# A change to a kernel

A Trainium2 kernel in raw Bass. Each change is traced through the code before it is run; then its result is given, and at the end why.

## The inputs

From the reference program:

~~~python
D_MODEL = 1024
BATCH = 1
SEQ = 256
DEPTH = 2
GRID_W = 64
CTX_LEN = 256
N_MIXERS = 2
N_ATTN_LAYERS = (DEPTH + 1) // 2
N_HGRN_LAYERS = DEPTH // 2
EPS = 1e-6
HEAD_DIM = 64
N_HEADS = D_MODEL // HEAD_DIM
N_KV_HEADS = 4
GROUP = N_HEADS // N_KV_HEADS
WINDOW = 128
BLOCK = 128
ROPE_THETA = 10000.0
ATTN_IN_W = (N_HEADS + 2 * N_KV_HEADS) * HEAD_DIM
HG_EXPAND = 128
HG_HEADS = D_MODEL // HG_EXPAND
HG_DK = HG_EXPAND
HG_DV = D_MODEL // HG_HEADS
HG_DF = HG_HEADS * HG_DK
HG_CHUNK = 32
HG_SPLITS = [HG_DF, 2 * HG_DF, 3 * HG_DF, 3 * HG_DF + D_MODEL]
HG_IN_W = 3 * HG_DF + 2 * D_MODEL
D_FF = 2816
CONV_W = 3
DEPTH_2 = 1
DIL_GROUPS = ((128, 1), (512, 4), (2048, 16))
DIL_HEADS = 4
DIL_WIDTH = len(DIL_GROUPS) * DIL_HEADS * HEAD_DIM
DIL_OUT = DIL_HEADS * HEAD_DIM
SWA_Q_HEADS = 16
SWA_KV_HEADS = 2
SWA_REP = SWA_Q_HEADS // SWA_KV_HEADS
SWA_WINDOW = 128
SWA_Q_WIDTH = SWA_Q_HEADS * HEAD_DIM
SWA_KV_WIDTH = SWA_KV_HEADS * HEAD_DIM
ATTN_BLOCK = 128
TOP_K = 4
def setup_inputs(seed=0):
    out = dict(first_inputs(seed))
    for name, value in second_inputs(seed + 1).items():
        if name != "x":
            out[name + "_2"] = value
    return out
def setup_inputs(seed=0):
    import zlib
    import numpy as np
    out = dict(_drawn_inputs(seed))
    spreads = {}
    factors = {'attn_q_gain': 8.0,
     'attn_k_gain': 6.031,
     'attn_sink': 8.0,
     'ffn_conv_b': 3.255,
     'sinks_2': 4.396,
     'b_gate_2': 8.0,
     'b_up_2': 8.0,
     'b_down_2': 6.51,
     'ln2_b_2': 2.842,
     'hgrn_o_gain': 2.685,
     'hgrn_lb_logits': 2.745,
     'router_b_2': 3.153}
    for name, (base, spread) in spreads.items():
        noise = np.random.default_rng([zlib.crc32(name.encode()), seed]).standard_normal(out[name].shape)
        drawn = base * np.exp(spread * noise) if base else spread * noise
        out[name] = __import__('jax').numpy.asarray(drawn.astype(out[name].dtype))
    for name, factor in factors.items():
        out[name] = (out[name] * factor).astype(out[name].dtype)
    return out
~~~

## The kernel

This version passes the check below. Parts that the changes do not touch are left out, as marked.

~~~python
from contextlib import ExitStack
import numpy as np
import concourse.bass as bass
from concourse import mybir
ALU = mybir.AluOpType
ACT = mybir.ActivationFunctionType
AX = mybir.AxisListType.X
F32 = mybir.dt.float32
F32R = mybir.dt.float32r
I32 = mybir.dt.int32
U8 = mybir.dt.uint8
P = 128
D = 1024
KC = D // P
SEQ, CTX = 256, 256
TOK = SEQ + CTX
NT, XT = TOK // P, SEQ // P
HD = 64
FF = 2816
FC = FF // P
# ... lines 21 to 26 stand in the diff
RING = 3
PASSES = -(-SEQ // SLOTS)
ITEMS = E * (PASSES - 1)
# ... lines 30 to 32 left out
def _lay():
    at = 0
    for name, n in (("ident", 128), ("cos", 64), ("sin", 64), ("sel2", 2), ("selb", 256), ("before", 128),
# ... lines 36 to 46 left out
def slopes():
    h = np.arange(1, 29, dtype=np.float32)
    return [float(v) for v in np.exp2(np.float32(-8.0) * h / np.float32(28))]
# ... lines 50 to 52 left out
    return np.repeat(scale.reshape(14, 2), HD, axis=1).T.astype(np.float32)
def constants():
    c = np.zeros((P, NCONST), np.float32)
    def put(name, v):
        at, n = CONST[name]
        c[:, at:at + n] = np.asarray(v, np.float32).reshape(-1, n) if np.ndim(v) else v
    p = np.arange(P)
    put("ident", np.eye(P))
    inv = (np.float32(10000.0) ** (-np.arange(16, dtype=np.float32) / np.float32(16))).astype(np.float32)
    t = np.arange(SEQ)
    ang = np.stack([(t // 64).astype(np.float32)[:, None] * inv, (t % 64).astype(np.float32)[:, None] * inv], 1)
    for name, f in (("cos", np.cos), ("sin", np.sin)):
        put(name, f(ang.astype(np.float32)).reshape(2, P, 32).transpose(1, 0, 2).reshape(P, 64))
    m = np.zeros((P, 2, 512), np.float32)
    for i in range(2):
        m[:, i, :SEQ] = np.where(np.abs((i * P + p)[:, None] - np.arange(SEQ)) <= 128, 0.0, -1e30)
    put("mask0", m.reshape(P, 1024))
    diff = P + p[:, None] - np.arange(SEQ)
    far = np.float32(1e33)
    d = np.stack([np.where((diff >= 0) & (diff <= lim) & (diff % dil == 0), diff, far)
                  for lim, dil in ((127, 1), (128, 1), (512, 4), (2048, 16))], 1)
    put("diff", -d.reshape(P, 1024))
    q, v = p % 32, np.arange(2)
    put("sel2", (q[:, None] == v).astype(np.float32))
    put("selb", np.repeat((q[:, None] == v).astype(np.float32), P, axis=1))
    put("before", (p[:, None] < p).astype(np.float32))
    put("slot", np.tile(np.arange(SLOTS, dtype=np.float32), (P, 2)))
    put("ones", np.ones((P, P)))
# ... lines 81 to 91 stand in the diff
        def sb(name, shape, dt=F32):
            return ctx.enter_context(nc.sbuf_tensor(name, shape, dt))
        def sem(name):
            return ctx.enter_context(nc.semaphore(name))
        PS = [ctx.enter_context(nc.psum_tensor(f"bank{i}", [P, 512], F32)) for i in range(BANKS)]
        ring_at = -(-nc.sbuf_base // 32) * 32
        ring = sb("ring", [P, RING, UNIT])
        arena_at = -(-nc.sbuf_base // 32) * 32
        arena = sb("arena", [P, 80 * 256])
        xr_at = -(-nc.sbuf_base // 32) * 32
        xr = sb("xr", [P, NT, D])
        hT_at = -(-nc.sbuf_base // 32) * 32
        hT = sb("hT", [P, KC, TOK])
        gb_at = -(-nc.sbuf_base // 32) * 32
        gb = sb("gb", [P, 4, D])
        modp_at = -(-nc.sbuf_base // 32) * 32
        modp = sb("modp", [P, 2, 512])
        xn_at = -(-nc.sbuf_base // 32) * 32
        xn = sb("xn", [P, 2, D])
        spare_at = -(-nc.sbuf_base // 32) * 32
        last_sums = sb("last_sums", [P, 4, TOK])
        rope_at = -(-nc.sbuf_base // 32) * 32
# ... lines 114 to 121 stand in the diff
        modT = sb("modT", [P, 2, 48, 2])
        coef = sb("coef", [P, 2, 2, KC, 2])
        stat = sb("stat", [P, 256])
        last_e = sb("last_e", [P, 4, SEQ])
# ... lines 126 to 134 left out
        ident = C("ident")
        def region(at, *shape):
            n = int(np.prod(shape))
            assert at + n <= 80 * 256, (at, n)
            v = arena[:, at:at + n]
            if len(shape) == 1:
                return v
            names = "abcd"[:len(shape)]
            return v.rearrange(f"p ({' '.join(names)}) -> p {' '.join(names)}",
                               **{k: s for k, s in zip(names, shape)})
        v0 = region(0, NT, NKV * HD)
# ... lines 146 to 168 left out
        hw_high = [high_low("hw_high0", [P, KC, 256], arena_at + 4 * (10240 + 2 * KC * TOK)),
                   high_low("hw_high1", [P, KC, 256], xn_at)]
        hw_first = high_low("hw_first", [P, KC, 256], spare_at)
        hw_low = high_low("hw_low", [P, RING, KC, 512], ring_at)
# ... lines 173 to 179 left out
        qx_high = high_low("qx_high", [P, KC, TOK], arena_at + 4 * 7168)
        qx_low = high_low("qx_low", [P, KC, TOK], hT_at)
        qw_high = [high_low(f"qw_high{j}", [P, KC, 256], arena_at + 4 * (11264 + 2048 * j)) for j in range(3)]
        Q_BLOCKS = (2, 0, 1)
        Q_HALVES = [(("qkv", b), z) for b in Q_BLOCKS for z in range(2)]
        o_high = high_low("o_high", [P, KC, TOK], arena_at + 4 * 11264)
        o_low = high_low("o_low", [P, KC, TOK], hT_at)
        wo_high = [high_low("wo_high0", [P, KC, 256], arena_at + 4 * 17408),
                   high_low("wo_high1", [P, KC, 256], spare_at),
                   high_low("wo_high2", [P, KC, 256], arena_at + 4 * 7168),
                   high_low("wo_high3", [P, KC, 256], arena_at + 4 * 9216)]
        WO_HALVES = [(("wo0", b), z) for b in range(2) for z in range(2)]
        diag = rope[:, :, :, :, :].rearrange("p w i t c -> p (w i t c)").rearrange("p (t c) -> p t c", t=NT)
# ... lines 193 to 199 stand in the diff
        w2_first = [high_low("w2_first0", [P, KC, 256], gb_at + 4 * 2 * D),
                    high_low("w2_first1", [P, KC, 256], spare_at)]
        w2_ring = [high_low(f"w2_high{j}", [P, KC, 256], arena_at + 4 * (14336 + 2048 * j)) for j in range(3)]
# ... lines 203 to 206 left out
        pa_high = high_low("pa_high", [P, 2, D], arena_at + 4 * (14336 + 2048 * (PA % 3)))
        wo2_high = [high_low(f"wo2_high{j}", [P, KC, 256], arena_at + 4 * at)
                    for j, at in enumerate((0, 2048, 4096, 12288))]
        keys_low = high_low("keys_low", [P, KC, 256], arena_at + 4 * 11520)
        values_high = high_low("values_high", [P, KC, P], modp_at)
        oA_high = high_low("oA_high", [P, 2, SEQ], rope_at)
        oA_low = high_low("oA_low", [P, 2, SEQ], const_at + -(-4 * CONST["mask0"][0] // 32) * 32)
        oB_high = high_low("oB_high", [P, KC, SEQ], xr_at + 4 * XT * D)
        oB_low = high_low("oB_low", [P, KC, SEQ], spare_at)
        m_high = high_low("m_high", [P, KC, SEQ], arena_at + 4 * 9472)
        m_low = high_low("m_low", [P, KC, SEQ], arena_at + 4 * 7424)
        rq = region(0, HG, SEQ)
        rv = region(2048, NT, D)
        rg = region(6144, XT, D)
        rk = region(8192, 4, TOK)
# ... lines 222 to 228 stand in the diff
        ro = region(17920, XT, D)
        aT = region(0, 6, SEQ)
# ... lines 231 to 237 left out
        wide_p = nc.alloc_sbuf_tensor_at("wide_p", [P, 2, 6 * SEQ], F32, offset=modp_at)
        P2 = [wide_p[:, 0, :], wide_p[:, 1, :], region(11520, 6 * SEQ)]
        PT2 = region(13056, 2, 512)
        junk = last_sums[:, 0:2, :].rearrange("p a b -> p (a b)")
        freed_w = nc.alloc_sbuf_tensor_at("freed_w", [P, 2, UNIT], F32, offset=xr_at + 4 * XT * D)
        assert hT_at == xr_at + 4 * NT * D and gb_at == hT_at + 4 * KC * TOK and UNIT * 2 == XT * D + KC * TOK + 2 * D
        moe_unit = [(ring[:, 1, :], ring[:, 2, :]), (region(0, UNIT), region(UNIT, UNIT)),
                    (ring[:, 0, :], region(2 * UNIT, UNIT)), (freed_w[:, 0, :], freed_w[:, 1, :])]
        M0 = (6 - RING) * UNIT
# ... lines 247 to 278 left out
        NL = len(LEVELS)
        group, reader, nth = {}, [], []
        seen = {"act": 0, "dve": 0}
        def add(key, who):
            assert key not in group, key
            group[key] = len(reader)
            reader.append(who)
            seen[who] += 1
            nth.append(seen[who])
# ... lines 288 to 297 left out
        def col_unit(key, w, lo, n=512):
# ... lines 299 to 322 left out
        ALL, XS = range(NT), range(XT)
# ... lines 324 to 371 left out
        def out2(u):
            tok = slice(u[1] * P, (u[1] + 1) * P)
# ... lines 374 to 380 left out
        rks = {(0, 0): rk, (0, 1): heads4(gb[:, 2:4, :].rearrange("p a b -> p (a b)")),
# ... lines 382 to 391 left out
        QL = [rQ, xn[:, 1, :].rearrange("p (h t) -> p h t", h=4)]
        last_q = C("mask0").rearrange("p (h t) -> p h t", h=4)
        KL = [rK, modp[:, :, :].rearrange("p a b -> p (a b)").rearrange("p (h t) -> p h t", h=4)]
# ... lines 395 to 454 left out
        for key in [("hq", 0), *HG_UNITS]:
# ... lines 456 to 462 left out
                    plan_pair("h1", 1)
                add(("hq", 4 * b + i) if name == "hq" else (*key, i), "act")
# ... lines 465 to 481 stand in the diff
        for b in range(2):
            col_unit(("wo1", b), a["hgrn_w_out"][0], b * 512)
# ... lines 484 to 528 left out
        for key in unit_no:
# ... lines 530 to 558 left out
        for key, n in unit_no.items():
# ... lines 560 to 570 left out
        for n, (key, pieces) in enumerate(zip(names, units)):
# ... lines 572 to 587 left out
        unit_landed = [sem(f"unit_landed{i}") for i in range(RING)]
        units_used = sem("units_used")
        psum_ready = sem("psum_ready")
# ... lines 591 to 603 left out
        SEM = {"psum_ready": psum_ready, "units_used": units_used, "w_low": w_low_v}
        freed = {"act": sem("freed_by_act"), "dve": sem("freed_by_dve")}
# ... lines 606 to 617 left out
            sem("squares_ready"), sem("squares_used"), sem("keys_doubled"), sem("queries_turned"),
            sem("context_queries_ready"))
# ... lines 620 to 625 stand in the diff
        max_ready, p_ready, sum_ready, pt_ready = sem("max_ready"), sem("p_ready"), sem("sum_ready"), sem("pt_ready")
        o_ready = sem("o_ready")
        state_k, kdec_ready, diff_ready, exp_ready, qk_scaled = (
            sem("gate_logs"), sem("kdec_ready"), sem("diff_ready"), sem("exp_ready"), sem("qk_scaled"))
        last_exp, last_scaled = sem("last_exp"), sem("last_scaled")
# ... lines 631 to 654 left out
        def helpers(eng, own, name):
            count, got, last = {}, {}, [-1]
            def do(ins, s=own, n=1):
                count[s.name] = count.get(s.name, 0) + n
                ins.then_inc(s, n)
                eng.wait_ge(s, count[s.name])
# ... lines 661 to 663 left out
            def await_next(s, n=1):
                got[s.name] = got.get(s.name, 0) + n
                eng.wait_ge(s, got[s.name])
            def take(key):
                g = group[key]
                assert reader[g] == name and g > last[0], key
                last[0] = g
                eng.wait_ge(psum_ready, g + 1)
                return PS[g % BANKS]
            def pe_past(key):
                eng.wait_ge(psum_ready, group[key] + 1)
            return do, signal, await_next, take, pe_past
# ... lines 676 to 688 left out
        def first_experts(sp):
# ... lines 690 to 695 left out
            sp.wait_ge(psum_ready, group[("wo2", 0, 1)] + 1)
            expert_half(sp, "w_up_2", 0, 1, 0, up_landed[0])
            sp.wait_ge(psum_ready, group[("wo2", 1, 1)] + 1)
            expert_half(sp, "w_up_2", 0, 1, 1, up_landed[0])
            expert_weights(sp, "w_down_2", 0, 2, down_landed[0])
            sp.wait_ge(psum_ready, group[("route",)] + 1)
# ... lines 702 to 733 left out
        def moe_sync(sp):
            sp.wait_ge(psum_ready, group[("pb", 3)] + 1)
# ... lines 736 to 757 left out
        def _(pool):
            def log_differences(d, b, n):
                h = LEVELS[n] if n < NL else P
                ref = h - 1 if d == 0 else h
                v = rbs[d, b][:, :, 0:SEQ].rearrange("p i (n c) -> p i n c", c=2 * h)
                o = EL[n % 2].rearrange("p i (n c) -> p i n c", c=2 * h)
# ... lines 764 to 770 stand in the diff
                        continue
                    if n == 0 and scan:
                        pool.wait_ge(qk_scaled, (NL + 1) * (scan - 1) + NL - 2)
                    elif scan or n > 1:
                        pool.wait_ge(qk_scaled, (NL + 1) * scan + n - 1)
# ... lines 776 to 781 left out
        def _(sp):
# ... lines 783 to 792 left out
            def level_masks():
                sp.dma_start(mask_in, a["masks"]).then_inc(masks_landed, 16)
# ... lines 795 to 799 left out
            early = {1: (constants,), 6: (score_masks, level_masks), 7: (gate_biases,)}
            sp.dma_start(cols[:, :], a["cols"]).then_inc(cols_landed, 16)
            tokens()
            for n, pieces in enumerate(units):
# ... lines 804 to 809 left out
                if n == unit_no[("w2", 4)]:
                    sp.wait_ge(psum_ready, group[("first2", 1, 1)] + 1)
                    for i, name in enumerate(("ln1_g_2", "ln1_b_2", "ln2_g_2", "ln2_b_2")):
                        sp.dma_start(gb[:, i, :], a[name][0].partition_broadcast(P)).then_inc(ln_landed, 16)
                if n == unit_no[("wo2", 1)]:
                    sp.wait_ge(psum_ready, group[("pa", 3)] + 1)
# ... lines 816 to 825 left out
        def _(pe):
            got = {}
            def await_next(s, n=1):
                got[s.name] = got.get(s.name, 0) + n
                pe.wait_ge(s, got[s.name])
            def bank(key):
                g = group[key]
                if g >= BANKS:
                    pe.wait_ge(freed[reader[g - BANKS]], nth[g - BANKS])
                return PS[g % BANKS]
            closed = [0]
            def close(ins, key):
                assert group[key] == closed[0], (key, group[key], closed[0])
                closed[0] += 1
                ins.then_inc(psum_ready, 1)
# ... lines 841 to 850 left out
            def mm(o, l, r, start, stop):
                return pe.matmul(o, l, r, start=start, stop=stop)
# ... lines 853 to 910 left out
            def ffn(l, T):
# ... lines 912 to 914 left out
                for j in range(FC // 2):
                    for i in range(2):
                        w = w_split[i]
                        for g, (name, low) in enumerate((("gate", w_low), ("val", w_low_v))):
# ... lines 919 to 922 left out
                            for n, (k, part, x) in enumerate(parts):
                                if j == 0 and i == 0 and g == 0 and n % 6 == 0:
                                    pe.wait_ge(x_low, x_before + 2 * T - 4 + k // 2 + 1)
# ... lines 926 to 931 left out
                def down(u, t, h):
                    n, s = min(4, FC - 4 * u), slot_of[unit_no["down", l, u]]
                    ps = bank(("down", l, t, h))
                    for i in range(n):
                        k = 4 * u + i
                        tok, col = slice(t * P, (t + 1) * P), slice(h * 512, (h + 1) * 512)
# ... lines 938 to 1029 left out
            def scores(t, g):
                tok = slice(t * P, (t + 1) * P)
# ... lines 1032 to 1077 left out
            for j, (key, z) in enumerate(HALVES):
# ... lines 1079 to 1086 left out
                if key[0] in ("hq", "hf"):
                    for i in range(2):
                        g, T = (("hq", 4 * key[1] + 2 * z + i), SEQ) if key[0] == "hq" else ((*key, 2 * z + i), TOK)
                        ps = bank(g)
                        for n, (k, wt, x) in enumerate(parts):
                            if j == 0 and i == 0 and n % 6 == 0:
                                pe.wait_ge(hx_low_ready, n // 6 + 1)
                            m = mm(ps[:, 0:T], wt[:, k, i * P:(i + 1) * P], x[:, k, 0:T], n == 0,
                                   n == len(parts) - 1)
                        close(m, g)
                else:
                    for t in (ALL if key[0] == "hv" else XS):
                        ps = bank((*key, t))
                        for n, (k, wt, x) in enumerate(parts):
                            m = mm(ps[:, 256 * z:256 * z + 256], x[:, k, t * P:(t + 1) * P], wt[:, k, :], n == 0,
                                   n == len(parts) - 1)
                        if z:
                            close(m, (*key, t))
# ... lines 1105 to 1108 left out
            def turn_keys(d, b, i):
                ps = bank(("kt", d, b, i))
                for t in range(2):
                    m = pe.transpose(ps[:, t * P:(t + 1) * P], kdec(d, b)[:, i, t * P:(t + 1) * P], ident)
                close(m, ("kt", d, b, i))
            def context_state(d, b, i):
                await_next(kd_turned)
                ps = bank(("st", d, b, i))
                h = 4 * b + i
# ... lines 1118 to 1160 stand in the diff
                    ps = bank(("turn", "o1", t, h))
                    for i in range(4):
                        m = pe.transpose(ps[:, i * P:(i + 1) * P], ro[:, t, (4 * h + i) * P:(4 * h + i + 1) * P], ident)
                    close(m, ("turn", "o1", t, h))
# ... lines 1165 to 1172 left out
            def in2_block(j, i, ps, chunks=range(KC)):
                hi, lo = high2(j), hw_low[:, unit(("w2", j // 2)), :, 256 * (j % 2):256 * (j % 2) + 256]
                parts = [(k, *p) for k in chunks for p in ((hi, x2_high), (hi, x2_low), (lo, x2_high))]
                for n, (k, wt, x) in enumerate(parts):
# ... lines 1177 to 1179 left out
            def in2_values(j, ps):
                hi, lo = high2(j), hw_low[:, unit(("w2", j // 2)), :, 256 * (j % 2):256 * (j % 2) + 256]
                parts = [(k, *p) for k in range(KC) for p in ((hi, x2_high), (hi, x2_low), (lo, x2_high))]
                for t in XS:
                    for i, (k, wt, x) in enumerate(parts):
# ... lines 1185 to 1223 left out
            def scores2(u):
                kind, t, w = u
                n, tok = keys2(u), slice(t * P, (t + 1) * P)
# ... lines 1227 to 1346 left out
            pe.wait_ge(freed["dve"], nth[-1])
# ... lines 1348 to 1467 left out
        def _(act):
            do, signal, await_next, take, pe_past = helpers(act, act_step, "act")
# ... lines 1470 to 1484 left out
            def split_pair(tag, v, l, i, high, high_sem, low_sem):
                tok = slice(v * SEQ, (v + 1) * SEQ)
                for q in range(4):
                    n = lows[low_sem.name] = lows.get(low_sem.name, -1) + 1
                    if q % 2 == 0:
# ... lines 1490 to 1492 left out
                        for c in range(2):
                            k, cut = 2 * q + c, slice(c * SEQ, (c + 1) * SEQ)
# ... lines 1495 to 1584 left out
            for t in ALL:
                v = 0 if t < XT else 1
                tok = slice(t * P, (t + 1) * P)
# ... lines 1588 to 1699 left out
            def take_half(j):
# ... lines 1701 to 1707 left out
                elif z:
                    for t in (ALL if key[0] == "hv" else XS):
                        ps = take((*key, t))
                        cut = (slice(None), t, slice(key[1] * 512, (key[1] + 1) * 512))
# ... lines 1712 to 1743 left out
            def take_keys(d, b, i):
                ps = take(("kt", d, b, i))
# ... lines 1746 to 1748 left out
            def take_state(d, b, i):
                ps = take(("st", d, b, i))
                do(act.activation(rS[:, i, :], ps[:, 0:P], ACT.Copy), F)
            def take_level(d, b, n):
                if n == NL:
                    ps = take(("lev", d, b, n, 0))
                    do(act.activation(rC[:, :, :], ps[:, :].rearrange("p (i c) -> p i c", i=4), ACT.Copy), F)
                    return
# ... lines 1757 to 1766 stand in the diff
                act.wait_ge(freed["dve"], nth[group["ro", 1, b, t]])
                for i in range(4 * b, 4 * b + 4):
                    do(act.activation(diag[:, t, :], ro[:, t, i * P:(i + 1) * P], ACT.Square,
                                      accum_out=stat[:, t * 8 + i:t * 8 + i + 1]))
            def wo1_part(j):
                (key, z) = WO1_HALVES[j]
                s, count = landed[unit_no[key]]
                act.wait_ge(unit_landed[s], count)
                do(act.activation(wo1_high[j][:, :, :], ring_col(s, 256 * z, 256), ACT.Copy), wo1_high_ready)
            def take_readout(d, b):
# ... lines 1777 to 1782 stand in the diff
                for b in range(2):
                    for n in range(NL + 1):
                        h = LEVELS[n] if n < NL else P
                        if (d, b) == (1, 1):
                            if n in (1, 2):
                                head_squares(0, n - 1)
# ... lines 1789 to 1795 stand in the diff
                            await_next(diff_ready)
                            back, seen_half = late_early(EL[n % 2], h, d)
                            do(act.activation(back, back, ACT.Exp))
# ... lines 1799 to 1812 stand in the diff
                            take_keys(d, b, n - 1)
                        if after(d, b) and n == 5:
# ... lines 1815 to 1820 stand in the diff
            head_roots(0)
            for t in XS:
                head_squares(1, t)
            head_roots(1)
            for h in range(2):
                for t in XS:
                    pe_past(("turn", "o1", t, h))
                    do(act.activation(o1_high[:, 4 * h:4 * h + 4, t * P:(t + 1) * P],
                                      PS[group["turn", "o1", t, h] % BANKS][:, :].rearrange("p (k q) -> p k q", k=4),
# ... lines 1830 to 2025 left out
        def _(dve):
            do, signal, await_next, take, pe_past = helpers(dve, dve_step, "dve")
# ... lines 2028 to 2033 left out
            def split_pair(tag, v, l, i, high, low, high_sem, low_sem):
                tok = slice(v * SEQ, (v + 1) * SEQ)
                for half in range(2):
                    q = 2 * half + 1
                    ps = take(("pair", tag, v, q))
                    for c in range(2):
                        k, cut = 2 * q + c, slice(c * SEQ, (c + 1) * SEQ)
# ... lines 2041 to 2043 left out
                    for q in (2 * half, 2 * half + 1):
                        await_next(high_sem)
                        cut = (slice(None), slice(2 * q, 2 * q + 2), tok)
# ... lines 2047 to 2190 left out
            for t in ALL:
                v = 0 if t < XT else 1
                tok = slice(t * P, (t + 1) * P)
# ... lines 2194 to 2224 left out
            for t in ALL:
# ... lines 2226 to 2239 left out
                by_head = ps.rearrange("p (g c) -> p g c", c=HD)
                double = kd[:, t, :].rearrange("p (g z c) -> p g z c", g=NKV, z=2)
                for z in range(2):
                    do(TT(double[:, :, z, :], by_head, st.unsqueeze(2).broadcast_to((P, NKV, HD)), ALU.mult),
# ... lines 2244 to 2247 left out
            for b in range(2):
                for t in ALL:
                    st = stat[:, t * NH + 8 * b:t * NH + 8 * b + 8]
                    if t < XT:
                        ps = take(("q", b, t))
                        o = xn[:, 0, t * 512:(t + 1) * 512]
                        if b:
                            pe_past(("qt", 0, t))
# ... lines 2256 to 2261 left out
                if b == 0:
                    q_half_low(5)
# ... lines 2264 to 2269 stand in the diff
            def out_low(j):
                (key, z) = WO_HALVES[j]
# ... lines 2272 to 2275 left out
            for i in range(STEPS):
                if i < len(ATT0):
                    t, g = ATT0[i]
                    st = stat[:, 64 + 24 * (i % 3):88 + 24 * (i % 3)]
                    for r in range(4):
                        if t < XT:
                            ps, mask = take(("score", t, g, r))[:, :], C("mask0", t * 512, TOK)
                        else:
                            key = ("score", t, g, r // 2)
                            ps = take(key) if r % 2 == 0 else PS[group[key] % BANKS]
# ... lines 2286 to 2305 left out
                if i > 1:
                    t, g = ATT0[i - 2]
                    cut = (slice(None), slice(2 * g, 2 * g + 2), slice(t * P, (t + 1) * P))
# ... lines 2309 to 2364 left out
            for t in XS:
                v = rg[:, t, :].rearrange("p (h c) -> p h c", h=HG)
                do(TT(v, v, ROW("og").unsqueeze(1).broadcast_to((P, HG, P)), ALU.mult))
            pe_past(unit_end[HG_UNITS[-1]])
            def decay_keys(d, b):
                await_next(kexp_ready)
                do(TT(kdec(d, b), kdec(d, b), rks[d, b][:, :, SEQ:TOK], ALU.mult), kdec_ready)
            for v, h, unused in ((QL[0], LEVELS[0], 1), (QL[1], LEVELS[1], 1), (KL[0], LEVELS[0], 0)):
                do(dve.memset(late_early(v, h, 0)[unused], 0.0))
            decay_keys(0, 0)
            def add_readout(d, b):
                for t in XS:
                    ps = take(("ro", d, b, t))
                    o = ro[:, t, b * 512:(b + 1) * 512]
                    do(TT(o, o, ps[:, :], ALU.add), F)
            ended = None
            for d in range(2):
                for b in range(2):
                    kx, qx = rks[d, b][:, :, 0:SEQ], rq[:, 4 * b:4 * b + 4, :]
                    def scale(n):
# ... lines 2385 to 2393 stand in the diff
                                   op1=ALU.mult), qk_scaled)
                            return
# ... lines 2396 to 2415 stand in the diff
                                pe_past(("ro", *ended, 1))
# ... lines 2417 to 2422 stand in the diff
                await_next(head_std)
                v = stat[:, 0:16].rearrange("p (t h) -> p t h", t=2)[:, :, 4 * b:4 * b + 4]
                do(dve.reciprocal(v, v))
                for t in XS:
                    o = ro[:, t, b * 512:(b + 1) * 512]
                    by_head = o.rearrange("p (h c) -> p h c", h=4)
                    do(TT(by_head, by_head, stat[:, t * 8 + 4 * b:t * 8 + 4 * b + 4].unsqueeze(2).broadcast_to((P, 4, P)),
# ... lines 2430 to 2440 left out
            for h in range(2):
                for t in XS:
                    cut = (slice(None), slice(4 * h, 4 * h + 4), slice(t * P, (t + 1) * P))
                    ps = take(("turn", "o1", t, h))[:, :].rearrange("p (k q) -> p k q", k=4)
                    await_next(o1_high_ready)
                    do(TT(o1_low[cut], ps, o1_high[cut].bitcast(F32), ALU.subtract), F)
# ... lines 2447 to 2473 left out
            def split_x2(t, h):
                cut = (slice(None), slice(4 * h, 4 * h + 4), slice(t * P, (t + 1) * P))
# ... lines 2476 to 2551 left out
            def merged_low(q):
                cut = (slice(None), slice(2 * q, 2 * q + 2), slice(None))
# ... lines 2554 to 2576 left out
            def mix(t, h, ps, *then):
                cut = (slice(None), t, slice(h * 512, (h + 1) * 512))
# ... lines 2579 to 2585 left out
            def ln_scale(t, g, after):
# ... lines 2587 to 2589 left out
                for h in range(2):
                    cut = slice(h * 512, (h + 1) * 512)
# ... lines 2592 to 2727 left out
def _rows(inputs):
# ... lines 2729 to 2739 left out
    const, masks = constants()
# ... lines 2741 to 2758 left out
~~~

## The check

Each version is built for the chip and then run in the instruction-level simulator with its race detector on. The run must end, and the outputs must be finite and agree with the reference within bounds. A version can fail by a data race, a semaphore race, a deadlock, NaN or inf, wrong values, a read of memory that it has not written, or a refusal by the build. The simulator fills memory that was never written with NaN and refuses most reads of bytes that still belong to an earlier tile.

## Change 1, to the kernel above

~~~diff
--- before.py
+++ after.py
@@ -21,6 +21,8 @@
 NH, NKV = 16, 4
 HG = 8
 LEVELS = [64, 32, 16, 8, 4, 2, 1]
+FINE = LEVELS[2:]
+GROUP32 = 32
 E = 32
 SLOTS = 64
 UNIT = 4096
@@ -81,11 +83,11 @@
     put("eps6", 1e-6)
     put("eps5", 1e-5)
     put("item", np.tile(np.arange(ITEMS + 2, dtype=np.float32), (P, 1)))
-    masks = np.zeros((P, 2, len(LEVELS), P), np.float32)
-    s, tt = p[:, None], p[None, :]
-    for n, h in enumerate(LEVELS):
-        fw = (s // (2 * h) == tt // (2 * h)) & (s % (2 * h) < h) & (tt % (2 * h) >= h)
-        masks[:, 0, n], masks[:, 1, n] = fw, fw.T
+    masks = np.zeros((P, 2, len(FINE), GROUP32), np.float32)
+    s, tt = (p % GROUP32)[:, None], np.arange(GROUP32)[None, :]
+    for n, h in enumerate(FINE):
+        masks[:, 0, n] = (s // (2 * h) == tt // (2 * h)) & (s % (2 * h) < h) & (tt % (2 * h) >= h)
+        masks[:, 1, n] = (s // (2 * h) == tt // (2 * h)) & (s % (2 * h) >= h) & (tt % (2 * h) < h)
     return c, masks.reshape(P, -1)
 def program(nc, a, out):
     with ExitStack() as ctx:
@@ -114,8 +116,9 @@
         rope = sb("rope", [P, 2, 2, XT, HD])
         const_at = -(-nc.sbuf_base // 32) * 32
         const = sb("const", [P, NCONST])
-        mask_in = last_sums[:, :, :].rearrange("p a b -> p (a b)")[:, 0:2 * len(LEVELS) * P]
-        masks = sb("masks", [P, 2 * len(LEVELS) * P], U8)
+        mask_in = last_sums[:, :, :].rearrange("p a b -> p (a b)")[:, 0:2 * len(FINE) * GROUP32]
+        masks = sb("masks", [P, 2 * len(FINE) * GROUP32], U8)
+        ident32 = sb("ident32", [P, GROUP32])
         cols = sb("cols", [P, NCOLS])
         rows = sb("rows", [P, NROWS])
         cT = sb("cT", [P, KC, 32])
@@ -193,7 +196,7 @@
         o1_high = high_low("o1_high", [P, KC, SEQ], hT_at)
         o1_low = high_low("o1_low", [P, KC, SEQ], hT_at + 4 * KC * SEQ)
         wo1_high = [high_low(f"wo1_high{j}", [P, KC, 256], at) for j, at in enumerate(
-            (arena_at + 4 * 8192, arena_at + 4 * 10240, xr_at + 4 * XT * D, gb_at + 4 * 2 * D))]
+            (ring_at + 4 * UNIT * (RING - 1), arena_at + 4 * 10240, xr_at + 4 * XT * D, gb_at + 4 * 2 * D))]
         WO1_HALVES = [(("wo1", b), z) for b in range(2) for z in range(2)]
         x2_high = high_low("x2_high", [P, KC, SEQ], hT_at)
         x2_low = high_low("x2_low", [P, KC, SEQ], hT_at + 4 * KC * SEQ)
@@ -222,7 +225,8 @@
         rE = region(12288, 4, SEQ)
         rQ = region(13312, 4, SEQ)
         rK = region(14336, 4, SEQ)
-        rA = region(15360, 2, 4, P)
+        rAs = [region(15360, 2, 4, P), region(8192, 2, 4, P)]
+        rFs = [region(19968, 2 * 4, GROUP32), region(20224, 2 * 4, GROUP32)]
         rC = region(16384, 4, P)
         rS = region(16896, 4, P)
         rD = region(17408, 2, 2, P)
@@ -465,17 +469,23 @@
         def after(d, b):
             return (d, 1) if b == 0 else (1, 0) if d == 0 else None
         ACT_LEVELS = (0, 1, NL)
-        for d in range(2):
-            for b in range(2):
-                for n in range(-1, NL + 1):
-                    for t in ([0] if n == NL else XS):
-                        add(("lev", d, b, n, t), "act" if n in ACT_LEVELS else "dve")
-                    if 1 <= n <= 4:
-                        add(("st", d, b, n - 1), "act")
-                    if 0 <= n < 4:
-                        add(("kt", d, b, n), "act")
-                for t in XS:
-                    add(("ro", d, b, t), "dve" if d else "act")
+        def tiles(n):
+            return XS if n in (0, 1) else [0]
+        SCANS = [(d, b) for d in range(2) for b in range(2)]
+        def plan_readout(d, b):
+            for t in XS:
+                add(("ro", d, b, t), "dve" if d else "act")
+        for scan, (d, b) in enumerate(SCANS):
+            for n in range(-1, NL + 1):
+                for t in tiles(n):
+                    add(("lev", d, b, n, t), "act" if n in ACT_LEVELS else "dve")
+                if n == 0 and scan:
+                    plan_readout(*SCANS[scan - 1])
+                if 1 <= n <= 4:
+                    add(("st", d, b, n - 1), "act")
+                if 0 <= n < 4:
+                    add(("kt", d, b, n), "act")
+        plan_readout(*SCANS[-1])
         for h in range(2):
             for t in XS:
                 add(("turn", "o1", t, h), "dve")
@@ -620,6 +630,8 @@
         rinv_ready, o_high_ready, wo_high_ready, wo_low_ready = (
             sem("query_scales_ready"), sem("o_high"), sem("wo_high"), sem("wo_low"))
         o_low_ready, masks_cast = sem("o_low"), sem("level_masks_ready")
+        coarse_zeroed, diagonals_act, diagonals_dve = (
+            sem("coarse_blocks_zeroed"), sem("diagonals_kept_by_act"), sem("diagonals_kept_by_dve"))
         rg_ready, head_sums, head_std, o1_high_ready, o1_low_ready, wo1_high_ready, wo1_low_ready = (
             sem("gates_silu"), sem("head_sums"), sem("head_std"), sem("o1_high"), sem("o1_low"), sem("wo1_high"),
             sem("wo1_low"))
@@ -764,7 +776,12 @@
                 pool.tensor_tensor(o, v, v[:, :, :, ref:ref + 1].broadcast_to((P, 4, SEQ // (2 * h), 2 * h)),
                                    ALU.subtract).then_inc(diff_ready, 1)
             pool.wait_ge(psum_ready, group[unit_end[HG_UNITS[-1]]] + 1)
-            for scan, (d, b) in enumerate((d, b) for d in range(2) for b in range(2)):
+            for scan, (d, b) in enumerate(SCANS):
+                if scan == 1:
+                    pool.wait_ge(qk_scaled, NL + 1)
+                elif scan:
+                    pool.wait_ge(psum_ready, group["ro", *SCANS[scan - 2], 1] + 1)
+                pool.memset(rAs[scan % 2][:, :, :, :], 0.0).then_inc(coarse_zeroed, 1)
                 pool.wait_ge(sums_ready, scan + 1)
                 for n in range(NL + 1):
                     if n == NL - 1:
@@ -1118,43 +1135,54 @@
                 for t in range(2):
                     m = mm(ps[:, 0:P], rD[:, i % 2, t, :], rv[:, XT + t, h * P:(h + 1) * P], t == 0, t == 1)
                 close(m, ("st", d, b, i))
-            for d in range(2):
+            def level(d, b, n):
+                if n >= 0:
+                    await_next(qk_scaled)
                 late = 1 - d
-                for b in range(2):
-                    rk = rks[d, b]
-                    await_next(kdec_ready)
-                    for n in range(-1, NL + 1):
-                        if n >= 0:
-                            await_next(qk_scaled)
-                        for t in ([late] if n == NL else XS):
-                            key = ("lev", d, b, n, 0 if n == NL else t)
-                            ps = bank(key)
-                            for i in range(4):
-                                if n < 0:
-                                    l, r = rk[:, i, t * P:(t + 1) * P], rq[:, 4 * b + i, t * P:(t + 1) * P]
-                                else:
-                                    st = 1 - t if n == NL else t
-                                    l, r = KL[n % 2][:, i, st * P:(st + 1) * P], QL[n % 2][:, i, t * P:(t + 1) * P]
-                                m = mm(ps[:, i * P:(i + 1) * P], l, r, True, True)
-                            close(m, key)
-                        if 1 <= n <= 4:
-                            context_state(d, b, n - 1)
-                        if 0 <= n < 4:
-                            turn_keys(d, b, n)
-                    pe.wait_ge(last_scaled, 2 * d + b + 1)
-                    pe.wait_ge(freed["dve"], nth[group["lev", d, b, NL - 1, 1]])
-                    pe.wait_ge(freed["act"], nth[group["lev", d, b, NL, 0]])
-                    for t in XS:
-                        key = ("ro", d, b, t)
-                        ps = bank(key)
+                for t in tiles(n):
+                    key = ("lev", d, b, n, t)
+                    ps = bank(key)
+                    if n in (0, 1, NL):
+                        q, k = (late, 1 - late) if n == NL else (t, t)
                         for i in range(4):
-                            h = 4 * b + i
-                            o = ps[:, i * P:(i + 1) * P]
-                            mm(o, last_q[:, i, t * P:(t + 1) * P], rS[:, i, :], True, False)
-                            if t == late:
-                                mm(o, rC[:, i, :], rv[:, 1 - late, h * P:(h + 1) * P], False, False)
-                            m = mm(o, rA[:, t, i, :], rv[:, t, h * P:(h + 1) * P], False, True)
-                        close(m, key)
+                            m = mm(ps[:, i * P:(i + 1) * P], KL[n % 2][:, i, k * P:(k + 1) * P],
+                                   QL[n % 2][:, i, q * P:(q + 1) * P], True, True)
+                    else:
+                        kx, qx = (rks[d, b], rq[:, 4 * b:4 * b + 4, :]) if n < 0 else (KL[n % 2], QL[n % 2])
+                        for j in range(2 * 4):
+                            for z in range(P // GROUP32):
+                                tok = slice(j // 4 * P + z * GROUP32, j // 4 * P + (z + 1) * GROUP32)
+                                m = mm(ps[z * GROUP32:(z + 1) * GROUP32, j * GROUP32:(j + 1) * GROUP32],
+                                       kx[:, j % 4, tok], qx[:, j % 4, tok], True, True)
+                    close(m, key)
+            def readout(scan, d, b):
+                late = 1 - d
+                pe.wait_ge(last_scaled, 2 * d + b + 1)
+                pe.wait_ge(diagonals_act, 2 * (scan + 1))
+                pe.wait_ge(diagonals_dve, 2 * (scan + 1))
+                pe.wait_ge(freed["act"], nth[group["lev", d, b, NL, 0]])
+                for t in XS:
+                    key = ("ro", d, b, t)
+                    ps = bank(key)
+                    for i in range(4):
+                        h = 4 * b + i
+                        o = ps[:, i * P:(i + 1) * P]
+                        mm(o, last_q[:, i, t * P:(t + 1) * P], rS[:, i, :], True, False)
+                        if t == late:
+                            mm(o, rC[:, i, :], rv[:, 1 - late, h * P:(h + 1) * P], False, False)
+                        m = mm(o, rAs[scan % 2][:, t, i, :], rv[:, t, h * P:(h + 1) * P], False, True)
+                    close(m, key)
+            for scan, (d, b) in enumerate(SCANS):
+                await_next(kdec_ready)
+                for n in range(-1, NL + 1):
+                    level(d, b, n)
+                    if n == 0 and scan:
+                        readout(scan - 1, *SCANS[scan - 1])
+                    if 1 <= n <= 4:
+                        context_state(d, b, n - 1)
+                    if 0 <= n < 4:
+                        turn_keys(d, b, n)
+            readout(len(SCANS) - 1, *SCANS[-1])
             for h in range(2):
                 await_next(o_ready)
                 for t in XS:
@@ -1757,10 +1785,10 @@
                 h = LEVELS[n]
                 for t in XS:
                     ps = take(("lev", d, b, n, t))[:, :].rearrange("p (i c) -> p i c", i=4)
-                    act.wait_ge(freed["dve"], nth[group["lev", d, b, -1, t]])
+                    act.wait_ge(coarse_zeroed, 2 * d + b + 1)
                     for at in range(0, P, 2 * h):
                         early, late = at + h * d, at + h * (1 - d)
-                        do(act.activation(rA[early:early + h, t, :, late:late + h],
+                        do(act.activation(rAs[b][early:early + h, t, :, late:late + h],
                                           ps[early:early + h, :, late:late + h], ACT.Copy),
                            F if at + 2 * h == P else act_step)
             def head_squares(b, t):
@@ -1777,6 +1805,12 @@
                 for t in XS:
                     ps = take(("ro", d, b, t))
                     do(act.activation(ro[:, t, b * 512:(b + 1) * 512], ps[:, :], ACT.Copy), F)
+            def keep_diagonals(d, b):
+                act.wait_ge(freed["dve"], nth[group["lev", d, b, NL - 1, 0]])
+                for z in range(2):
+                    cut = slice(z * GROUP32, (z + 1) * GROUP32)
+                    do(act.activation(rAs[b][cut, :, :, cut].rearrange("p t i c -> p (t i) c"), rFs[b][cut, :, :],
+                                      ACT.Copy), diagonals_act)
             context_decay(0, 0)
             ended = None
             for d in range(2):
@@ -1789,7 +1823,7 @@
                             if n >= 4:
                                 wo1_part(n - 4)
                         if h == 1:
-                            pe_past(("lev", d, b, n - 2, 1))
+                            pe_past(("lev", d, b, n - 2, 0))
                             le = [late_early(v, h, d)[1] for v in (KL[n % 2], rks[d, b][:, :, 0:SEQ])]
                             do(act.activation(le[0], le[1], ACT.Copy, scale=-1.0), exp_ready)
                         else:
@@ -1799,14 +1833,15 @@
                             do(act.activation(seen_half, seen_half, ACT.Exp, scale=-1.0), exp_ready)
                         if n == 0 and ended:
                             take_level(*ended, NL)
-                        if n == 1 and ended and ended[0] == 0:
-                            take_readout(*ended)
+                            keep_diagonals(*ended)
                         if n == 3:
                             if ended:
                                 act.wait_ge(last_scaled, 2 * d + b)
                             do(act.activation(last_e[:, :, :], rbs[d, b][:, :, 0:SEQ], ACT.Exp), last_exp)
                         if n - 1 in ACT_LEVELS:
                             take_level(d, b, n - 1)
+                        if n == 1 and ended and ended[0] == 0:
+                            take_readout(*ended)
                         if 2 <= n <= 5:
                             take_state(d, b, n - 2)
                         if 1 <= n <= 4:
@@ -1815,6 +1850,7 @@
                             context_decay(*after(d, b))
                     ended = d, b
             take_level(*ended, NL)
+            keep_diagonals(*ended)
             def head_roots(b):
                 v = stat[:, 0:16].rearrange("p (t h) -> p t h", t=2)[:, :, 4 * b:4 * b + 4]
                 do(act.activation(v, v, ACT.Sqrt, bias=C("eps6")[:, 0:1], scale=1.0 / P), head_std)
@@ -2264,6 +2300,7 @@
             signal(ss_ready)
             dve.wait_ge(masks_landed, 16)
             do(dve.tensor_copy(masks[:, :], mask_in), masks_cast)
+            do(dve.tensor_reduce(ident32[:, :], ident.rearrange("p (g c) -> p c g", c=GROUP32), AX, ALU.add))
             await_next(std_ready)
             do(dve.reciprocal(stat[:, 0:64], stat[:, 0:64]), rinv_ready)
             dve.wait_ge(mask0_landed, 16)
@@ -2385,9 +2422,9 @@
                         h = LEVELS[n] if n < NL else P
                         await_next(exp_ready)
                         if n >= 2:
-                            pe_past(("lev", d, b, n - 2, 1))
+                            pe_past(("lev", d, b, n - 2, tiles(n - 2)[-1]))
                         elif ended:
-                            pe_past(("lev", *ended, NL, 0) if n else ("lev", *ended, NL - 1, 1))
+                            pe_past(("lev", *ended, NL, 0) if n else ("lev", *ended, NL - 1, 0))
                         le = [late_early(v, h, d) for v in (EL[n % 2], QL[n % 2], KL[n % 2], qx, kx)]
                         if h == 1:
                             do(STT(out=le[1][0], in0=le[4][0], scalar=1.0, in1=le[3][0], op0=ALU.subtract,
@@ -2396,20 +2433,24 @@
                         do(TT(le[1][0], le[3][0], le[0][0], ALU.mult))
                         do(TT(le[2][1], le[4][1], le[0][1], ALU.mult), qk_scaled)
                     def keep(n):
-                        for t in XS:
-                            ps = take(("lev", d, b, n, t))[:, :].rearrange("p (i c) -> p i c", i=4)
-                            if n < 0:
-                                do(TT(rA[:, t, :, :], ps, ident.unsqueeze(1).broadcast_to((P, 4, P)), ALU.mult), F)
-                            else:
-                                at = (d * NL + n) * P
-                                m = masks[:, at:at + P].unsqueeze(1).broadcast_to((P, 4, P))
-                                do(dve.copy_predicated(rA[:, t, :, :], m, ps), F)
+                        ps = take(("lev", d, b, n, 0))[:, 0:2 * 4 * GROUP32].rearrange("p (j c) -> p j c", c=GROUP32)
+                        if n < 0:
+                            do(TT(rFs[b], ps, ident32[:, :].unsqueeze(1).broadcast_to((P, 2 * 4, GROUP32)), ALU.mult), F)
+                            return
+                        at = (d * len(FINE) + n - 2) * GROUP32
+                        m = masks[:, at:at + GROUP32].unsqueeze(1).broadcast_to((P, 2 * 4, GROUP32))
+                        do(dve.copy_predicated(rFs[b], m, ps), F)
+                    def keep_diagonals():
+                        for z in range(2, P // GROUP32):
+                            cut = slice(z * GROUP32, (z + 1) * GROUP32)
+                            do(dve.tensor_copy(rAs[b][cut, :, :, cut].rearrange("p t i c -> p (t i) c"), rFs[b][cut, :, :]),
+                               diagonals_dve)
                     for n in range(NL + 1):
                         scale(n)
-                        if n == 0 and ended and ended[0]:
-                            add_readout(*ended)
                         if n - 1 not in ACT_LEVELS:
                             keep(n - 1)
+                        if n == 1 and ended and ended[0]:
+                            add_readout(*ended)
                         if n == 5:
                             await_next(last_exp)
                             if ended:
@@ -2417,6 +2458,7 @@
                             do(TT(last_q, qx, last_e[:, :, :], ALU.mult), last_scaled)
                         if after(d, b) and n == 6:
                             decay_keys(*after(d, b))
+                    keep_diagonals()
                     ended = d, b
             add_readout(*ended)
             def normed(b):
~~~

### Trace

1. The hunks in order.
- Constants: `FINE = LEVELS[2:]` (16, 8, 4, 2, 1), `GROUP32`; masks shrink to [P, 2, 5, 32].
- SBUF: `mask_in` and `masks` have 320 elements, and `ident32` [P, 32] is new.
- `wo1_high[0]` moves from arena 8192 to ring slot 2.
- `rA` becomes `rAs` at 15360 and 8192; `rFs` sits at 19968 and 20224.
- The group plan gets one tile for n = -1 and n >= 2, and `ro` moves behind level 0 of the next scan.
- New semaphores: `coarse_zeroed`, `diagonals_act`, `diagonals_dve`.
- Pool zeroes `rAs` per scan.
- PE: `level` and `readout`, with 32x32 products for the fine levels.
- ACT: coarse copies, `keep_diagonals`, and `take_readout` placed later.
- DVE: `ident32` reduce, compact `keep`, `add_readout` at `n == 1`, `keep_diagonals`.

2. Masks. For n = 2, h = 16 and 2h = 32, so every fine pair lies inside one 32-token block. The index `(d * len(FINE) + n - 2) * GROUP32` runs from 0 to 9*32 = 288, ending at 320. The backward mask has s late and tt early, which is the old `fw.T`. `ident32` sums ident over four groups and gives 1 where p % 32 == c. This closes.

3. Space. `masks` falls from 1792 to 320 bytes per partition and `ident32` adds 128. `rFs` ends at 20224 + 256 = 20480 = 80*256, so `region` accepts it. `ro` covers 17920 to 19968, so there is no overlap with it. This closes.

4. Fine matmuls. For z = 3 and j = 7 the output is `ps[96:128, 224:256]`, with K = 128, M = 32, N = 32. The Trainium skill's tensor engine page allows column tiles at 0/32/64/96. Each product starts and stops its own group, so clearing bits in a bank and quadrant loses no partial sum. `keep` reads columns 0 to 255 over all 128 partitions, all of them written. This closes.

5. Bank order. For scan 1 the plan gives lev -1; lev 0 (two tiles); ro of scan 0 (two); kt 0; lev 1 (two); st 0; kt 1; and so on. PE runs `level`, then `readout(scan - 1)` at n = 0, then `context_state`, then `turn_keys`: the same order. ACT at n = 1 takes lev 0, then the readout, then keys 0: ascending. DVE takes lev -1 at n = 0, ro at n = 1 (when `ended[0]` is 1), and lev 2 at n = 3: ascending. The asserts in `take` and `close` hold.

6. Is `rAs[1]` zeroed over live `rk`? `pool.wait_ge(qk_scaled, NL + 1)` waits for 8, all the scales of scan 0. By then DVE has read `kx` for the last time, and `scale(2)` onward has waited for level 0 on PE, so level -1, which reads `rk`, is past. ACT's read of `rks` at h == 1 precedes its `exp_ready`, which DVE awaited. The placement of `kdec` and the later `rks` is in omitted lines, so it is not decided here. For scans 2 and 3 the wait is for `ro` t = 1 two scans back, the last reader of that buffer.

7. Diagonals. ACT copies z = 0, 1 after `freed["dve"]` reaches level 6; DVE copies z = 2, 3 after its own waited `do`. DVE has no direct wait on `coarse_zeroed`. However, ACT waits for it in `take_level(d, b, 0)` at n = 1 and posts later `exp_ready` increments that DVE awaits, so the memset is ordered first. `readout` waits for 2*(scan+1) on both semaphores, and each engine adds 2 per scan. This closes for scans 0 to 2.

8. Moving `add_readout` on DVE. Who waits for its frees? `head_squares(b, t)` on ACT contains `act.wait_ge(freed["dve"], nth[group["ro", 1, b, t]])`. ACT calls `head_squares(0, n - 1)` for `(d, b) == (1, 1)` and `n in (1, 2)`. In the loop body this stands before the `if h == 1` / `else` branch that posts `exp_ready` for the same n.

9. Scan 3 by hand, with `ended = (1, 0)`. ACT at n = 0 emits `exp_ready` for level 0, then takes lev(1,0,NL) and keeps the diagonals. DVE at n = 0 runs `scale(0)` and `keep(-1)`, whose F increment brings `freed["dve"]` to nth[lev(1,1,-1,0)]; call it D. Between that group and ro(1,0,0) the plan holds only lev(1,1,0,0) and lev(1,1,0,1), both read by "act". So nth[ro(1,0,0)] = D + 1.

10. ACT at n = 1 runs `head_squares(0, 0)` first and waits for D + 1. DVE at n = 1 runs `scale(1)` first, which begins with `await_next(exp_ready)` for level 1. Only after that does it reach `if n == 1 and ended and ended[0]: add_readout(*ended)`. ACT's level-1 `exp_ready` comes from `do(act.activation(seen_half, ...), exp_ready)`, behind the blocked wait.

11. Could another increment break the cycle? Each n posts one `exp_ready`: either the h == 1 copy or the `seen_half` Exp. DVE consumes one per `scale`, so no surplus exists. `freed["dve"]` rises only when DVE releases a group, and DVE is stopped. Both engines run their streams in program order, so neither can pass its wait. Before the change, `add_readout` followed `scale(0)`, so the ro frees came before `scale(1)` and ACT was released. The cycle is new.

12. Remaining places. The `wo1_high[0]` move into ring slot 2 is first used at n = 4 of scan 3, after the block. PE's level 1 of scan 3 needs `qk_scaled` from `scale(1)`, so PE also stops. Pool ends up waiting on `qk_scaled` as well.

13. Weighing. The masks, bank order, zeroing and diagonals hold on the printed lines. In scan (1,1), ACT waits for DVE's readout release of (1,0), while DVE waits for ACT's level-1 exponentials before making that release. The cycle exists on every schedule. Forecast: the run stops in a deadlock between ACT and DVE at n = 1 of the last scan.

Verdict before the run: it deadlocks (chance of passing: 3 in 100).

### Result

The version deadlocked.

~~~text
DeadlockException: Deadlock detected!
simulate(): machine quiescent with 19 timeline(s) still parked — deadlock:
  core 0 I-13386: parked on SemWait { wait: SyncWait { sync_type: semaphore, id: 137, ant_name: Some("freed_by_dve"), wait_mode: sem_ge_imm, wait_value: Some(170), wait_reg: None }, receive_overhead_ns: 8 }
  core 0 I-16560: parked on SemWait { wait: SyncWait { sync_type: semaphore, id: 186, ant_name: Some("exp_ready"), wait_mode: sem_ge_imm, wait_value: Some(26), wait_reg: None }, receive_overhead_ns: 11 }
  core 0 I-167: parked on SemWait { wait: SyncWait { sync_type: semaphore, id: 187, ant_name: Some("qk_scaled"), wait_mode: sem_ge_imm, wait_value: Some(26), wait_reg: None }, receive_overhead_ns: 35 }
[cut]
~~~

## Trying a fix

Step 10 found it: `exp_ready` 26 is 3*8 + 2, level 1 of scan 3; `freed_by_dve` 170 is the ACT wait in `head_squares(0, 0)`. Pool's `qk_scaled` 26 follows. ACT must post level 1 first; shifting both squares one level keeps `add_readout` deferred.

~~~diff
--- before.py
+++ after.py
@@ -1819,6 +1819,6 @@
                         h = LEVELS[n] if n < NL else P
                         if (d, b) == (1, 1):
-                            if n in (1, 2):
-                                head_squares(0, n - 1)
+                            if n in (2, 3):
+                                head_squares(0, n - 2)
                             if n >= 4:
                                 wo1_part(n - 4)
~~~

At n = 2 ACT has already posted level 1's `exp_ready`, taken level 0 and released its banks, so DVE can finish `scale(1)` and `add_readout(1, 0)` without anything further from ACT. Both squares still precede `head_roots(0)` and `wo1_part(0)`. The shift adds no group, count or storage. The main risk is a fault hidden so far: `wo1_high[0]` in ring slot 2 first matters at n = 4, and the slot's other users stand in omitted lines. Chance of passing: 73 in 100.

The patched version read memory that it had not written, or went out of bounds.

~~~text
RuntimeError: Attempt to read data for sbuf tensor ring (id: 6) accessed memory that's potentially conflicting with
  - wo1_high0_79 (line 160, 
~~~

### A second try, on top of the first

The first fault is gone: nothing is parked, and a fault that it hid now shows. A read through `ring` meets bytes last written as `wo1_high0`. Change 1 put that tile at `ring_at + 4 * UNIT * (RING - 1)`, the first 2048 of slot 2's 4096 words, while `wo1_part` still reads raw units with `ring_col`; likely a `wo1` or following unit sits there. The move made way for `rAs[1]`, arena 8192 to 9216, inside the old place 8192 to 10240. That buffer's last reader is PE's `readout` of scan 3, whereas `wo1_part(0)` runs at n = 4. A repair must keep `wo1_high0` out of the ring and start it after `("ro", 1, 1, 1)`. `wo1_high_ready` is one count, and consumers likely take halves in order, so all four parts move together.

~~~diff
--- before.py
+++ after.py
@@ -197,5 +197,5 @@
         o1_low = high_low("o1_low", [P, KC, SEQ], hT_at + 4 * KC * SEQ)
         wo1_high = [high_low(f"wo1_high{j}", [P, KC, 256], at) for j, at in enumerate(
-            (ring_at + 4 * UNIT * (RING - 1), arena_at + 4 * 10240, xr_at + 4 * XT * D, gb_at + 4 * 2 * D))]
+            (arena_at + 4 * 8192, arena_at + 4 * 10240, xr_at + 4 * XT * D, gb_at + 4 * 2 * D))]
         WO1_HALVES = [(("wo1", b), z) for b in range(2) for z in range(2)]
         x2_high = high_low("x2_high", [P, KC, SEQ], hT_at)
@@ -1821,6 +1821,4 @@
                             if n in (2, 3):
                                 head_squares(0, n - 2)
-                            if n >= 4:
-                                wo1_part(n - 4)
                         if h == 1:
                             pe_past(("lev", d, b, n - 2, 0))
@@ -1852,4 +1850,7 @@
             take_level(*ended, NL)
             keep_diagonals(*ended)
+            pe_past(("ro", *ended, 1))
+            for j in range(4):
+                wo1_part(j)
             def head_roots(b):
                 v = stat[:, 0:16].rearrange("p (t h) -> p t h", t=2)[:, :, 4 * b:4 * b + 4]
~~~

The arena address returns to its former place, so later users of those bytes meet the old order of the halves. PE's last readout needs only diagonals, bank releases and `last_scaled`, all posted before ACT's new wait, so no cycle forms. The counts of `wo1_high_ready` stay at four, in order. The remaining risks are an omitted reader that relied on the earlier issue of the halves, and a further fault in the last phases that no run has reached. Chance of passing: 77 in 100.

The patched version passed the check.

The patch cures the faults that the runs showed: neither the cycle nor the ring conflict is left. It was not run on a chip. "A repair must keep `wo1_high0` out of the ring and start it after `("ro", 1, 1, 1)`" is too wide: the wait belongs to arena 8192. The bytes of parts 1 to 3 do not need it; the patch holds those parts back from levels 5 to 7 to keep the one count in order. "All posted before ACT's new wait" is not exact either: DVE posts its own diagonals, possibly later. No cycle forms because those posts need only signals that ACT gave before that wait. The slot's user and the consumers' order were guesses at left-out lines.

## Why change 1 failed

A wait may stand ahead of a post only if the release it waits for does not need that post. Before change 1, DVE's `add_readout` followed `scale(0)`, so of scan 3's `exp_ready` posts its release needed only the one for level 0.

The second fault is one of lifetime. Bytes reused under another name must be past their last read, and the new data must stay until its own last read. The run shows that ring slot 2 did not keep this rule while `wo1_high[0]` lived there. Before the change arena 8192 kept it, because `rA` stood only at 15360. With `rAs[1]` on those bytes, that place is free only once PE's last readout is past, which `pe_past(("ro", *ended, 1))` now supplies.

A chip would hang too at the cycle (not run). The waits are the kernel's own, and the Trainium skill calls the ScalarE and VectorE queues strict FIFO and names unsatisfiable semaphore waits as a cause of hangs.

The trace in hindsight. The forecast was right, by the real cause. Steps 8 to 11 decided it.

Step 12 only dated the first use of ring slot 2, and step 3 did not ask whether the slot was free. The first try's run answered: it was not, a fault that the deadlock had hidden.

Step 6 left the placement of `kdec` and the later `rks` undecided because those lines are omitted. The patched version keeps `rAs[1]` at arena 8192 and passes with the race detector on, so the run found no conflict there.

To carry over. When a producer's release is moved later in one engine's loop, find every wait on that release in the other engines and check that no signal the producer now needs first is posted behind such a wait. Run the last scan as well, since here only `(1, 1)` contains the waiting call. When a change moves a buffer, check both lifetimes at the new address too, since a deadlock can hide a conflict that comes later.
